# A change to a kernel

A Trainium2 kernel in raw Bass. Each change is traced through the code before it is run; then its result is given, and at the end why.

## The inputs

From the reference program:

~~~python
D_MODEL = 1024
BATCH = 1
SEQ = 256
DEPTH = 2
N_MIXERS = 2
SB_HEADS = 16
SB_HEAD_DIM = D_MODEL // SB_HEADS
SB_BLOCK = 128
RET_HEADS = 4
RET_QK_DIM = D_MODEL // RET_HEADS
RET_V_DIM = 2 * D_MODEL // RET_HEADS
RET_CHUNK = 128
ROPE_BASE = 10000.0
MLP_HIDDEN = 4 * D_MODEL
RMS_EPS = 1e-6
GN_EPS = 1e-6
N_SB_LAYERS = (DEPTH + N_MIXERS - 1) // N_MIXERS
N_RET_LAYERS = DEPTH // N_MIXERS
F32 = jnp.float32
DEPTH_2 = 1
N_META = 16
BLOCK = 128
PAD = BLOCK - N_META
EPS = 1e-6
NEG_INF = -1e30
H_A = 8
DK_A = 128
DV_A = 128
CONV_K = 4
CHUNK = 64
H_B = 8
DH_B = 128
FORGET_BIAS = 2.0
N_KEYS = 128
N_EXPERTS = N_KEYS * N_KEYS
H_P = 8
D_QP = 256
TOPK = 16
PEER_BLOCK = 256
A_QK = H_A * DK_A
A_V = H_A * DV_A
B_W = H_B * DH_B
BRANCH_W = A_V
CONV_CH = 2 * A_QK + A_V
IN_SIZES = (CONV_CH, A_V, H_A, H_A, 3 * B_W, H_B, 2 * D_MODEL)
IN_COLS = 2 * A_QK + 2 * A_V + 2 * H_A + 3 * B_W + H_B + 2 * D_MODEL
_drawn_inputs = setup_inputs
def setup_inputs(seed=0):
    out = dict(first_inputs(seed))
    for name, value in second_inputs(seed + 1).items():
        if name != "x":
            out[name + "_2"] = value
    return out
def setup_inputs(seed=0):
    import zlib
    import numpy as np
    out = dict(_drawn_inputs(seed))
    spreads = {}
    factors = {'norm_mix_2': 4.606,
     'o_norm_a_2': 8.0,
     'q_norm_b_2': 8.0,
     'k_norm_b_2': 8.0,
     'f_bias_2': 4.861,
     'norm_ffn_2': 8.0,
     'peer_wq_2': 4.04,
     'peer_sub_keys_2': 3.98,
     'expert_u_2': 4.446,
     'expert_v_2': 4.003}
    for name, (base, spread) in spreads.items():
        noise = np.random.default_rng([zlib.crc32(name.encode()), seed]).standard_normal(out[name].shape)
        drawn = base * np.exp(spread * noise) if base else spread * noise
        out[name] = jnp.asarray(drawn.astype(out[name].dtype))
    for name, factor in factors.items():
        out[name] = (out[name] * factor).astype(out[name].dtype)
    return out
~~~

## The kernel

This version passes the check below. Parts that the changes do not touch are left out, as marked.

~~~python
from contextlib import ExitStack
import numpy as np
import concourse.bass as bass
from concourse import mybir
F32 = mybir.dt.float32
F32R = mybir.dt.float32r
I32 = mybir.dt.int32
U32 = mybir.dt.uint32
ALU = mybir.AluOpType
ACT = mybir.ActivationFunctionType
AX = mybir.AxisListType.X
P = 128
D = 1024
KD = D // P
S = 256
NT = S // P
# ... lines 17 to 25 left out
KEYS, TOPK, PEER_H = 128, 16, 8
EPS = 1e-6
BANK = 512
BLK = 2048
SLOTS = 2
PARTS = 2
NUV = 16
# ... lines 33 to 40 stand in the diff
ROWS_K = BLK // BANK
LN_EXP = "natural_log_exp_and_others"
TILES = [(0, META), (META, P), (META + P, P)]
AT_ONCE = ("ident", "ones", "from_here", "g_mix0", "g_mix1", "g_mlp0", "g_mlp1", "g_mixer", "g_peer_cols")
FIRST_BLOCK = ("sb_keep", "sb_cap", "cos", "sin", "decay", "g_final")
PEER_ONLY = ("g_peer", "keys", "iota")
# ... lines 47 to 57 left out
def weight_stream(a):
    w_in = a["w_in_2"][0]
    at = np.cumsum([0, CONV_CH, D, H2, H2, CONV_CH, H2, 2 * D])
    sb, ret = a["w_sb_in"][0], a["w_ret_in"][0]
    parts = [
# ... lines 63 to 76 left out
    where, at = {}, 0
# ... lines 78 to 87 left out
    before = (p < f)
# ... lines 89 to 128 left out
        self.sem, self.start, self.total = nc.alloc_semaphore(name), {}, 0
# ... lines 130 to 132 left out
    def at(self, stage, k):
        return self.start[stage] + k
class Steps:
    def __init__(self, nc, name):
        self.sem, self.n = nc.alloc_semaphore(name), 0
    def of(self, ins):
        ins.then_inc(self.sem, 1)
# ... lines 140 to 143 left out
        self.name, self.first, self.n = name, first, n
COLS = (("mlp_up0", 16), ("ret_qk", 8), ("mlp_up1", 16), ("conv", 12), ("branch_b", 4), ("queries", 8))
STREAM = (("sb_v", 4), ("sb_qk", 8), ("sb_out", 4), ("mlp_up0", 16), ("mlp_down0", 16), ("ret_qk", 8), ("ret_vg", 16),
          ("ret_out", 8), ("mlp_up1", 16), ("mlp_down1", 16), ("conv", 12), ("fa_qkv", 12), ("delta_z", 4),
          ("gates", 8), ("branch_a", 4), ("branch_b", 4), ("mix_out", 4), ("queries", 8))
N_BLOCKS = sum(n for _, n in STREAM)
HALVES = {"sb_v": 2, "sb_out": 2, "mlp_down0": 2, "ret_out": 2, "mlp_down1": 2, "mix_out": 2}
# ... lines 151 to 153 left out
HALF_BLOCKS = [(name, s, sub) for name, n in (("fa_qkv", 12), ("delta_z", 4), ("gates", 8), ("branch_a", 4))
# ... lines 155 to 167 left out
ROW_BUFFER, ROW_TURN, ROW_PRIOR = [], [], []
# ... lines 169 to 181 left out
SCORE_BANK = (0, 1, 2, 3, 0, 2, 3, 2)
class Program:
    def __init__(self, nc, ins, out, where):
        self.nc, self.ins, self.out, self.where = nc, ins, out, where
# ... lines 186 to 188 left out
    def place(self, name, shape, dt=F32):
        n = 4 * int(np.prod(shape[1:]))
        t = self.nc.alloc_sbuf_tensor_at(name, shape, dt, offset=self.top)
        self.top += (n + 31) // 32 * 32
        self.most = max(self.most, self.top)
        return t
    def place_constants(self, group):
        t = self.place("sb_" + group, [P, self.ins["constants_" + group].shape[1]])
        for name, (rows, at, n) in self.where[group].items():
            self.C[name] = t[0:rows, at:at + n]
        return t
    def memory(self):
# ... lines 201 to 203 left out
        self.psum = nc.alloc_psum_tensor("banks", [P, 8 * BANK], F32)
        slots = self.top
        self.raw = [self.place(f"weights{s}", [P, BLK]) for s in range(SLOTS)]
        self.w_hi = [self.place(f"weights_hi{s}", [P, BLK], F32R) for s in range(SLOTS)]
        self.w_lo = [self.place(f"weights_lo{s}", [P, BLK], F32R) for s in range(SLOTS)]
# ... lines 209 to 214 left out
        self.rstd = self.place("rstd", [P, 4])
# ... lines 216 to 281 left out
        at = self.top
# ... lines 283 to 298 left out
        at = self.top
# ... lines 300 to 303 left out
        at = self.top
# ... lines 305 to 311 left out
        self.scores = self.place("key_scores", [P, NT, 2 * PEER_H * KEYS])
        self.queries = self.place("queries", [P, 2, 2, S])
        self.pick_from = self.place("pick_from", [P, 2 * KEYS])
        rest = self.top
        self.pick_rest = self.place("pick_rest", [P, 2 * KEYS])
        self.top = rest
        self.hot = self.place("hot", [P, 2, TOPK, TOPK])
        self.best = self.place("best", [P, 2, TOPK])
        self.best_at = self.place("best_at", [P, 2, TOPK], U32)
        self.best_atf = self.place("best_atf", [P, 2, TOPK])
        self.cand_at = self.place("cand_at", [P, TOPK], U32)
# ... lines 323 to 328 stand in the diff
        self.gate = self.place("gate", [P, UNITS, TOPK])
        self.act_in = self.place("act_in", [P, UNITS, TOPK])
        self.coef = self.place("coef", [P, UNITS, TOPK])
        self.diag = self.place("diag", [P, TOPK, P])
        self.uv = [self.place(f"uv_rows{j}", [P, 2 * D]) for j in range(EARLY)]
        self.top = slots
        slots_of = [self.place(f"uv_rows{EARLY + j}", [P, 2 * D]) for j in range(3 * SLOTS)]
        self.ahead = self.uv[EARLY - AHEAD:]
        self.uv = self.uv[:EARLY - AHEAD] + slots_of[:SLOTS] + self.ahead + [slots_of[j] for j in (2, 4, 3, 5)]
# ... lines 338 to 342 left out
    def signals(self):
# ... lines 344 to 346 left out
        self.now_landed = nc.alloc_semaphore("now_landed")
        self.always_landed = nc.alloc_semaphore("always_landed")
        self.first_landed = nc.alloc_semaphore("first_landed")
        self.meta_landed = nc.alloc_semaphore("meta_landed")
        self.peer_landed = nc.alloc_semaphore("peer_landed")
        self.stored = nc.alloc_semaphore("stored")
        self.block_full = [nc.alloc_semaphore(f"block_full{i}") for i in range(SLOTS)]
# ... lines 354 to 360 stand in the diff
        self.st, at = {}, 0
        for name, n in STREAM:
            self.st[name] = Dense(name, at, n)
            at += n
        self.freed_v, self.freed_a = s("cols_banks_freed_by_vector"), s("cols_banks_freed_by_scalar")
# ... lines 366 to 376 left out
        for name, halves in HALVES.items():
# ... lines 378 to 380 left out
        self.rooted = s("roots_made")
# ... lines 382 to 434 left out
                 "back": 3, "A": 3, "T0": 3, "B": 13, "M": 15, "M1": 15, "Z": 15, "T": 15, "ks": 2,
                 "rhs": 2, "pv": 3, "vn": 3, "sp": 2, "po": 2, "state": 2, "out": 2}
        self.d = {n: s("d_" + n) for n in names}
# ... lines 438 to 444 stand in the diff
        self.branch_hi = nc.alloc_semaphore("branch_hi_made")
# ... lines 446 to 452 stand in the diff
            nc.alloc_semaphore(n) for n in ("indices", "neg_top", "gate_exp", "dots", "gelu", "coefs", "diagonals", "rows_added",
                                            "h_final"))
    def attended(self, step, stage, n):
        return self.attention[step].sem, self.attention[step].at(stage, n)
    def bank(self, b, width=BANK):
        return self.psum[:, b * BANK:b * BANK + width]
    def banks(self, first, n, width=BANK):
        return self.psum[:, first * BANK:(first + n) * BANK].rearrange("p (b n) -> p b n", b=n)[:, :, 0:width]
    def sync_blocks(self):
        w, own = self.ins["weights"], N_BLOCKS - AHEAD
        for b in range(own):
            if b == own - 1:
                self.sp.wait_ge(self.rows_done.sem, self.rows_done.at("mix_out", 4))
                self.sync_ahead(own)
                self.sync_ahead(own + 1)
            if b >= SLOTS:
                self.sp.wait_ge(self.lo_made, PARTS * (b - SLOTS + 1))
            self.sp.dma_start(self.raw[b % SLOTS][:, :], w[b]).then_inc(self.block_full[b % SLOTS], 16)
        self.sync_ahead(own + 2)
        self.sync_ahead(own + 3)
    def sync_ahead(self, b):
        j = b - (N_BLOCKS - AHEAD)
        self.sp.dma_start(self.ahead[j][:, :], self.ins["weights"][b]).then_inc(self.ahead_full[j], 16)
    def landing(self, b):
        j = b - (N_BLOCKS - AHEAD)
        if j >= 0:
            return self.ahead[j], (self.ahead_full[j], 16)
        return self.raw[b % SLOTS], (self.block_full[b % SLOTS], 16 * (b // SLOTS + 1))
    def scalar_split(self, b):
        if b >= N_BLOCKS:
            return
        n = BLK // PARTS
        raw, landed = self.landing(b)
        self.act.wait_ge(*landed)
        if b >= SLOTS:
            self.act.wait_ge(self.blocks_read, b - SLOTS + 1)
# ... lines 489 to 513 stand in the diff
        self.pe.matmul(out, wh, xl, start=False, stop=False)
        return self.pe.matmul(out, wl, xh, start=False, stop=last)
    def cols_freed(self, name, s):
        if name in PUT and s % 2 == 0:
            return self.freed_v.sem, self.freed_v.at(name, s // 2 + 1)
        return self.freed_a.sem, self.freed_a.at(name, s // 2 + 1 if name in PUT else s + 1)
    def tensor_cols(self, name, x, width, turned=None, s0=0, s1=None):
        pe, st = self.pe, self.st[name]
        xh, xl = x
        for s in range(s0, s1 or st.n):
            b = st.first + s
            pe.wait_ge(self.lo_made, PARTS * (b + 1))
# ... lines 526 to 536 left out
            mm.then_inc(self.blocks_read, 1)
# ... lines 538 to 543 left out
    def tensor_rows(self, name, n_k, x, turned=None, ready=None, between=None):
        pe, st, halves = self.pe, self.st[name], HALVES[name]
        per_half = n_k // ROWS_K
        for u in range(halves):
            for kb in range(per_half):
                b = st.first + u * per_half + kb
                last = u == halves - 1 and kb == per_half - 1
# ... lines 551 to 558 left out
                pe.wait_ge(self.lo_made, PARTS * (b + 1))
# ... lines 560 to 571 left out
                mm.then_inc(self.blocks_read, 1)
        if turned:
            for t in range(NT):
                pe.wait_ge(self.rows_done.sem, self.rows_done.at(name, NT * (halves - 1) + t + 1))
# ... lines 576 to 603 left out
    def scalar_rows(self, name, turned=None, gain=None):
        st = self.st[name]
        last = st.first + st.n - 1
# ... lines 607 to 611 left out
    def vector_rows(self, name, n_k, evac, turned=None, gain=None):
        st, halves = self.st[name], HALVES[name]
        per_half = n_k // ROWS_K
        for u in range(halves):
            for kb in range(per_half):
                b = st.first + u * per_half + kb
                last = u == halves - 1 and kb == per_half - 1
                if last and turned:
                    self.vector_turned(turned, gain, 0, KD // 2)
                if kb == per_half - 1:
                    self.dve.wait_ge(self.tile0.sem, self.tile0.at(name, u + 1))
                    evac(u, 0, self.rows_bank(name, u, 0)).then_inc(self.rows_done.sem, 1)
                    self.dve.wait_ge(self.blocks_read, b + 1)
# ... lines 625 to 631 stand in the diff
            dve.wait_ge(self.tile0.sem, self.tile0.at(name, u + 1))
            self.add_to_h(u, 0, self.rows_bank(name, u, 0)).then_inc(self.rows_done.sem, 1)
            if u:
                self.vector_turned(turned, gain, 0, KD // 2)
            dve.wait_ge(self.blocks_read, b + u + 1)
# ... lines 637 to 640 left out
    def scalar_turned(self, name, gain, k0, k1):
        for k in range(k0, k1):
            self.act.wait_ge(self.turned.sem, self.turned.at(name, k + 1))
            self.act.activation(self.x[0][:, k, 0:S], self.turned_bank(name, k), ACT.Copy, scale=gain[:, k:k + 1]).then_inc(self.turned_hi.sem, 1)
    def vector_turned(self, name, gain, k0, k1):
        for k in range(k0, k1):
            self.dve.wait_ge(self.turned_hi.sem, self.turned_hi.at(name, k + 1))
            self.dve.scalar_tensor_tensor(self.x[1][:, k, 0:S], self.turned_bank(name, k), gain[:, k:k + 1], self.x[0][:, k, 0:S], ALU.mult,
                                          ALU.subtract).then_inc(self.turned_lo.sem, 1)
# ... lines 650 to 655 left out
    def scalar_put(self, name, dst, width):
        st = self.st[name]
        for s in range(st.n):
            self.act.wait_ge(self.blocks_read, st.first + s + 1)
            self.scalar_split(st.first + s + SLOTS)
            if s % 2 == 1:
                self.act.activation(dst[:, 2 * s:2 * s + 2, :], self.cols_bank(name, s, width), ACT.Copy).then_inc(self.freed_a.sem, 1)
    def vector_put(self, name, dst, width):
        st = self.st[name]
        for s in range(st.n):
            self.dve.wait_ge(self.blocks_read, st.first + s + 1)
            self.vector_split(st.first + s + SLOTS)
            if s % 2 == 0:
                self.dve.tensor_copy(dst[:, 2 * s:2 * s + 2, :], self.cols_bank(name, s, width)).then_inc(self.freed_v.sem, 1)
# ... lines 670 to 681 left out
    def gpsimd_roots(self, name):
        pool, r = self.pool, self.stat
        for t in range(NT):
# ... lines 685 to 690 left out
            pool.tensor_tensor(self.rstd[:, t:t + 1], r[:, 4 + t:5 + t], self.power[:, :], ALU.pow).then_inc(self.rooted.sem, 1)
    def vector_diag(self, name, roots):
        self.dve.wait_ge(self.rooted.sem, self.rooted.at(name, 1))
        self.dve.tensor_scalar(self.diag_root[0][:, :], self.C["ident"][:, :], roots[:, 0:1], None, ALU.mult).then_inc(self.diag_v.sem, 1)
    def scalar_diag(self, name, roots):
        self.act.wait_ge(self.rooted.sem, self.rooted.at(name, 2))
        self.act.activation(self.diag_root[1][:, :], self.C["ident"][:, :], ACT.Copy, scale=roots[:, 1:2]).then_inc(self.diag_a.sem, 1)
# ... lines 698 to 707 left out
    PAIRS = SB_H // 2
# ... lines 709 to 721 left out
        for part in range(4):
# ... lines 723 to 738 left out
        for part in range(4):
            self.tensor_stick_out(1, part)
        self.tensor_turn_rest("sb_out", "mlp0")
    def tensor_stick_block(self, i, part):
        pe, sub, key = self.pe, part % 2, part // 2
        b = self.st["sb_qk"].first + 2 * i + key
        if sub == 0:
            pe.wait_ge(self.lo_made, PARTS * (b + 1))
# ... lines 747 to 753 left out
        if sub:
            mm.then_inc(self.blocks_read, 1)
    def tensor_stick_out(self, kb, part):
        pe, t, u = self.pe, part % 2, part // 2
        b = self.st["sb_out"].first + 2 * kb + u
        if t == 0:
            pe.wait_ge(self.lo_made, PARTS * (b + 1))
# ... lines 761 to 774 left out
        if t == 1:
            mm.then_inc(self.blocks_read, 1)
        if kb == 1 and part == 2:
            self.tensor_turn_first("sb_out", "mlp0")
    def tensor_stick_logits(self, c):
# ... lines 780 to 790 left out
        mm.then_inc(self.attention["scores"].sem, 1)
# ... lines 792 to 812 left out
    def scalar_stick(self):
# ... lines 814 to 817 left out
        act.dma_start(self.t_first[:, :], self.ins["constants_first"]).then_inc(self.first_landed, 16)
# ... lines 819 to 823 left out
        act.activation(self.junk_a[:, 0:S], self.bank(0, S), ACT.Copy, scale=SB_D ** -0.5).then_inc(self.roots_moved.sem, 1)
# ... lines 825 to 827 left out
        for i in range(1, 5):
            c = 2 * (i - 1)
            act.wait_ge(self.blocks_read, qk + 2 * i)
            act.activation(self.sb_qk[:, 8 + c:10 + c, :], self.bank(5).rearrange("p (two n) -> p two n", two=2),
                           ACT.Copy).then_inc(self.sb_put_k, 1)
# ... lines 833 to 842 left out
        last = self.PAIRS - 1
# ... lines 844 to 850 left out
        act.dma_start(self.t_always[:, :], self.ins["constants_always"]).then_inc(self.always_landed, 16)
        act.dma_start(self.meta[:, :], self.ins["meta"]).then_inc(self.meta_landed, 16)
    def scalar_stick_soft(self, c):
        act = self.act
        act.wait_ge(*self.attended("scores", "sb", c + 1))
        if c >= 3:
            act.wait_ge(*self.attended("differences", "sb", c - 2))
        if c == 0:
            act.wait_ge(self.rooted.sem, self.rooted.at("sb", NT))
        z = self.banks(6, 2, 384)
        act.activation(self.sb_z[:, c % 3, :, 0:S], z[:, :, 0:S], ACT.Copy, scale=self.rstd[:, 0:1])
        act.activation(self.sb_z[:, c % 3, :, S:384], z[:, :, S:384], ACT.Copy, scale=self.rstd[:, 1:2]).then_inc(self.attention["moved"].sem, 1)
# ... lines 863 to 869 left out
    def scalar_stick_out(self, c):
        self.act.wait_ge(*self.attended("values", "sb", c + 1))
        self.act.activation(self.sb_o[0][:, c, :], self.bank(2 * (c % 2), S), ACT.Copy).then_inc(self.sb_out_hi, 1)
    def vector_stick(self):
# ... lines 874 to 879 left out
        dve.wait_ge(self.rooted.sem, self.rooted.at("sb", NT))
        for t in range(NT):
            dve.tensor_scalar(self.diag_root[t][:, :], self.C["ident"][:, :], self.rstd[:, t:t + 1], None, ALU.mult).then_inc(self.diag_v.sem, 1)
# ... lines 883 to 905 left out
        last = self.PAIRS - 1
# ... lines 907 to 960 left out
        st = self.st[up]
# ... lines 962 to 976 left out
        st = self.st[up]
# ... lines 978 to 1043 left out
        mm.then_inc(self.attention["scores"].sem, 1)
# ... lines 1045 to 1081 left out
    def scalar_retention(self):
# ... lines 1083 to 1086 left out
        for hd in range(RET_H):
            for gate, dst, func, put in ((0, self.ret_v, ACT.Copy, self.ret_v_put), (1, self.ret_g, ACT.Silu, self.ret_g_put)):
# ... lines 1089 to 1092 left out
                for t in range(NT):
                    act.activation(dst[:, t, self.head_columns(hd)], self.bank(4 + 2 * gate + t), func,
                                   scale=self.rstd[:, t:t + 1]).then_inc(put, 1)
# ... lines 1096 to 1113 left out
        both = self.ret_qk[:, o:o + 4, :].rearrange("p (h two) n -> p h two n", two=2)
# ... lines 1115 to 1128 left out
        dve, st, vg, out = self.dve, self.st["ret_qk"], self.st["ret_vg"].first, self.st["ret_out"].first
# ... lines 1130 to 1215 left out
        dve, st = self.dve, self.st["mlp_down1"]
# ... lines 1217 to 1250 left out
        act, st = self.act, self.st["mlp_down1"]
# ... lines 1252 to 1338 left out
        at = slice(quarter * QUARTER, quarter * QUARTER + H2)
# ... lines 1340 to 1367 left out
    def vector_lam(self, i):
        dve, C, row, step = self.dve, self.C, self.row, self.v_step
        def then(ins):
            step.of(ins)
            dve.wait_ge(step.sem, step.n)
# ... lines 1373 to 1433 left out
        act.activation(squares, squares, ACT.Exp, scale=-0.5).then_inc(self.rms_ready.sem, 1)
    def tensor_conv(self):
        pe, st = self.pe, self.st["conv"]
# ... lines 1437 to 1464 left out
        act, pad, st = self.act, CONV_K - 1, self.st["conv"]
# ... lines 1466 to 1499 left out
    def vector_conv(self):
        dve, pad, st, step = self.dve, CONV_K - 1, self.st["conv"], self.v_step
        w = self.C["conv"].rearrange("p (c k) -> p c k", k=CONV_K)
        for s in range(st.n):
# ... lines 1504 to 1506 left out
            for tap in range(pad):
                for sub in range(2):
# ... lines 1509 to 1512 left out
                    ins = dve.scalar_tensor_tensor(out, x, wt, out, ALU.mult, ALU.add)
# ... lines 1514 to 1532 left out
    def each(self, constant, n, at=0):
# ... lines 1534 to 1549 left out
        name, s, sub = HALF_BLOCKS[i]
        return name, s, sub, self.st[name].first + s
    def fill_made(self, i):
        name, s, sub, b = self.fill(i)
# ... lines 1554 to 1556 left out
        name, s, sub, b = self.fill(i)
# ... lines 1558 to 1573 left out
        name, s, sub, b = self.fill(i)
# ... lines 1575 to 1585 left out
        name, s, sub, b = self.fill(i)
# ... lines 1587 to 1595 left out
    def tensor_delta(self, group):
# ... lines 1597 to 1640 left out
        for lvl in range(1, 7):
            for t in self.active(lvl):
                n, i, half = TILES[t][1], self.level_count(lvl, t), P // 2
# ... lines 1644 to 1663 left out
            for t in self.active(lvl):
                n, i, half = TILES[t][1], self.level_count(lvl, t), P // 2
# ... lines 1666 to 1756 left out
    def vector_delta(self, group):
        dve, d, step = self.dve, self.d, self.v_step
        q, k, v = self.group_qkv(group)
        last = self.d_last
# ... lines 1761 to 1783 left out
        for t, (c, n) in enumerate(TILES):
# ... lines 1785 to 1789 left out
            first = dve.tensor_tensor(at, kk[:, 0:HG * n].rearrange("p (h n) -> p h n", h=HG), self.d_gam[0:n, :, tile], ALU.mult)
# ... lines 1791 to 1796 left out
            dve.tensor_tensor(at, at, self.each("earlier", n), ALU.mult).then_inc(d["masked"].sem, 1)
# ... lines 1798 to 1872 left out
    def tensor_outs(self):
# ... lines 1874 to 1876 left out
        pe.wait_ge(self.fill_moved, 24)
# ... lines 1878 to 1910 left out
    def scalar_branch_hi(self, c):
        heads = slice(2 * c, 2 * c + 2)
        self.act.wait_ge(self.rms_scaled.sem, self.rms_scaled.at("outs", 8 + c + 1))
        self.act.activation(self.branch[0][0][:, heads, :], self.delta_outputs()[:, heads, :], ACT.Copy).then_inc(self.branch_hi, 1)
    def vector_branch_lo(self, c):
        heads = slice(2 * c, 2 * c + 2)
        self.dve.wait_ge(self.branch_hi, c + 1)
        self.dve.tensor_tensor(self.branch[0][1][:, heads, :], self.delta_outputs()[:, heads, :], self.branch[0][0][:, heads, :],
                               ALU.subtract).then_inc(self.branch_lo, 1)
    def vector_outs(self):
# ... lines 1921 to 1927 left out
        for t, (c, n) in enumerate(TILES):
            for half in range(2):
                dve.wait_ge(self.fa_turned, j + 1)
                dve.tensor_copy(self.fa_v[0:n, t, half * 512:half * 512 + 512], self.bank(j)[0:n, :]).then_inc(self.fa_v_put, 1)
# ... lines 1932 to 1951 left out
    def tensor_forgetting(self):
        pe, C = self.pe, self.C
        q, k = self.fa_qkv[:, 0:H2, :], self.fa_qkv[:, H2:2 * H2, :]
        for i in range(H2 + 2):
            if i < H2:
# ... lines 1957 to 1966 left out
                mm.then_inc(self.attention["scores"].sem, 1)
# ... lines 1968 to 1996 left out
    def scalar_forgetting(self):
        act, fs = self.act, self.fa_stat
        for i in range(H2 + 3):
# ... lines 2000 to 2006 left out
            if h >= 0:
                act.wait_ge(*self.attended("outputs", "fa", h + 1))
                act.activation(self.branch[1][0][:, h, 0:S], self.spent(1)[:, h // HG, h % HG, :], ACT.Copy).then_inc(self.branch_hi, 1)
# ... lines 2010 to 2021 left out
    def vector_forgetting(self):
        dve, C, step, fs = self.dve, self.C, self.v_step, self.fa_stat
        for i in range(H2 + 3):
            if 1 <= i <= H2:
# ... lines 2026 to 2029 left out
                dve.tensor_tensor(y, self.bank(FILL_BANK, S), y, ALU.mult).then_inc(self.fill_moved, 1)
            if i < H2:
                dve.wait_ge(*self.attended("scores", "fa", i + 1))
# ... lines 2033 to 2061 left out
            if h >= 0:
                dve.wait_ge(self.branch_hi, 4 + h + 1)
                dve.tensor_tensor(self.branch[1][1][:, h, 0:S], self.spent(1)[:, h // HG, h % HG, :], self.branch[1][0][:, h, 0:S],
                                  ALU.subtract).then_inc(self.branch_lo, 1)
# ... lines 2066 to 2069 left out
        self.tensor_rows("mix_out", KD, self.branch[0], "peer",
                         lambda kb: (self.cols_done_v.sem, self.cols_done_v.at("branch_b", 2 * kb + 2)))
    def scalar_merge(self):
        act, st = self.act, self.st["branch_b"]
        act.activation(self.y[1][:, :, :], self.y[1][:, :, :], ACT.Sigmoid).then_inc(self.gates_b, 1)
        for s in range(st.n):
            self.scalar_split(st.first + s + SLOTS)
            act.wait_ge(self.merged, s + 1)
            if s == 0:
                act.dma_start(self.t_peer[:, :], self.ins["constants_peer"]).then_inc(self.peer_landed, 16)
            act.activation(self.branch[0][0][:, 2 * s:2 * s + 2, :], self.y[0][:, 2 * s:2 * s + 2, :], ACT.Copy).then_inc(self.merged_hi, 1)
        self.scalar_rows("mix_out", "peer", self.C["g_peer_cols"])
    def vector_merge(self):
        dve, y, step, st = self.dve, self.y, self.v_step, self.st["branch_b"]
        self.vector_split(st.first - 1 + SLOTS)
        dve.wait_ge(self.fill_moved, len(HALF_BLOCKS))
        dve.wait_ge(self.gates_b, 1)
        for s in range(st.n):
            at = slice(2 * s, 2 * s + 2)
            dve.wait_ge(self.blocks_read, st.first + s + 1)
            dve.tensor_tensor(y[1][:, at, :], self.cols_bank("branch_b", s, S), y[1][:, at, :], ALU.mult).then_inc(self.y_gated, 1)
            dve.wait_ge(self.y_gated, s + 1)
            dve.tensor_tensor(y[0][:, at, :], y[0][:, at, :], y[1][:, at, :], ALU.add).then_inc(self.merged, 1)
            self.vector_split(st.first + s + SLOTS)
            dve.wait_ge(self.merged_hi, s + 1)
            dve.tensor_tensor(self.branch[0][1][:, at, :], y[0][:, at, :], self.branch[0][0][:, at, :],
                              ALU.subtract).then_inc(self.cols_done_v.sem, 1)
        dve.wait_ge(self.h_normed, 2)
# ... lines 2098 to 2111 stand in the diff
                    mm = pe.matmul(ps[:, o:o + KEYS], self.queries[:, s % 2, j, t * P:(t + 1) * P], keys[:, c * KEYS:(c + 1) * KEYS],
                                   start=True, stop=True)
            mm.then_inc(self.keyed, 1)
        xh, xl = self.x
# ... lines 2116 to 2123 stand in the diff
            w = [y[b % SLOTS][:, :].rearrange("p (k n) -> p k n", k=KD) for y in (self.w_hi, self.w_lo)]
            for sub in range(2):
                f = slice(sub * P, (sub + 1) * P)
                for k in range(KD):
                    if s == 0 and sub == 0:
# ... lines 2129 to 2148 stand in the diff
        if n == UNITS * TOPK - 1:
# ... lines 2150 to 2161 stand in the diff
    def scalar_experts(self):
# ... lines 2163 to 2178 stand in the diff
            if s == 3:
                self.scalar_gate(0)
            if s == 5:
                self.scalar_group(0, 0, 0, FIRST_ROWS)
        scored(st.n - 1)
        self.scalar_gate(1)
        for u in range(UNITS):
            for g, (k0, k1) in enumerate(GROUPS[u]):
# ... lines 2187 to 2194 left out
    def scalar_group(self, u, g, k0, k1):
        act = self.act
        act.wait_ge(self.dots, u * TOPK + k1)
        act.activation(self.coef[:, u, k0:k1], self.act_in[:, u, k0:k1], ACT.Gelu).then_inc(self.gelu, 1)
        act.wait_ge(self.coefs, sum(len(x) for x in GROUPS[:u]) + g + 1)
        for k in range(k0, k1):
            n = u * TOPK + k
            if n >= TOPK and (k % 4 == 0 or k == k0):
                act.wait_ge(self.added, n - TOPK + min(4 - k % 4, k1 - k))
            act.activation(self.diag[:, k, :], self.C["ident"][:, :], ACT.Copy, scale=self.coef[:, u, k:k + 1]).then_inc(self.diags, 1)
    def vector_experts(self):
        dve, st = self.dve, self.st["queries"]
        self.vector_squares("peer", self.tokens[:, 0, :])
# ... lines 2208 to 2226 stand in the diff
                self.vector_choose(1, "halves")
            elif s == 6:
                self.vector_choose(1, "pairs")
                self.vector_choose(1, "index")
            if s == 2:
                dve.wait_ge(self.peer_landed, 16)
                for t in range(NT):
                    dve.wait_ge(self.rooted.sem, self.rooted.at("peer", t + 1))
# ... lines 2235 to 2237 left out
        for u in range(UNITS):
            for g, (k0, k1) in enumerate(GROUPS[u]):
# ... lines 2240 to 2243 left out
                if g == 2 * int(u == 0) and u + NT < UNITS:
                    for part in self.CHOICE:
                        self.vector_choose(u + NT, part)
                if g == 1 and u == UNITS - 1:
                    self.vector_sum(0)
        self.vector_sum(1)
    def vector_sum(self, t):
# ... lines 2251 to 2257 stand in the diff
    CHOICE = ("halves", "pairs", "index")
    def vector_choose(self, u, part):
        dve, step, i, t = self.dve, self.v_step, u // NT, u % NT
        w2 = self.pick_rest
        def then(ins):
            step.of(ins)
            dve.wait_ge(step.sem, step.n)
        def top16(values, rest, val, idx):
            then(dve.max(val[:, 0:8], values))
            step.of(dve.max_index(idx[:, 0:8], val[:, 0:8], values))
            then(dve.match_replace(rest, val[:, 0:8], values, NEG))
# ... lines 2269 to 2276 stand in the diff
        if part == "pairs":
            self.vector_pairs(u, then, top16)
            return
        step.of(dve.tensor_scalar(self.part[:, 0, :], self.cand_at[:, :], 4, None, ALU.logical_shift_right))
        then(dve.tensor_scalar(self.part[:, 1, :], self.cand_at[:, :], TOPK - 1, None, ALU.bitwise_and))
        then(dve.tensor_copy(self.partf[:, :, :], self.part[:, :, :]))
        for j in range(2):
            then(dve.tensor_tensor(self.hot[:, j], self.C["iota"][:, None, :].to_broadcast([P, TOPK, TOPK]),
# ... lines 2285 to 2290 stand in the diff
        dve.tensor_scalar(self.soft[:, u, 0:1], self.cand[:, u, 0:1], -1.0, None, ALU.mult).then_inc(self.neg_top, 1)
    def vector_pairs(self, u, then, top16):
        dve, w, w2 = self.dve, self.pick_from, self.pick_rest
        then(dve.tensor_copy(self.best_atf[:, :, :], self.best_at[:, :, :]))
        then(dve.tensor_tensor(w[:, :].rearrange("p (a b) -> p a b", a=TOPK), self.best[:, 0, :, None].to_broadcast([P, TOPK, TOPK]),
                               self.best[:, 1, None, :].to_broadcast([P, TOPK, TOPK]), ALU.add))
        top16(w[:, :], w2[:, :], self.cand[:, u, :], self.cand_at)
    def vector_dots(self, u, k0, k1):
        dve, t = self.dve, u % NT
        for k in range(k0, k1):
            n = u * TOPK + k
            rows = self.uv[ROW_BUFFER[n]][:, 0:D]
            dve.wait_ge(self.uv_in[ROW_BUFFER[n]], 16 * ROW_TURN[n])
            dve.tensor_tensor_reduce(rows, rows, self.tokens[:, t, :], 1.0, 0.0, ALU.mult, ALU.add,
                                     self.act_in[:, u, k:k + 1]).then_inc(self.dots, 1)
    def vector_coefs(self, u, g, k0, k1):
# ... lines 2307 to 2311 left out
        dve.wait_ge(self.gelu, sum(len(x) for x in GROUPS[:u]) + g + 1)
        dve.scalar_tensor_tensor(self.coef[:, u, k0:k1], self.coef[:, u, k0:k1], self.soft[:, u, 2:3], self.gate[:, u, k0:k1],
                                 ALU.mult, ALU.mult).then_inc(self.coefs, 1)
# ... lines 2315 to 2326 stand in the diff
                elif n in (EARLY + SLOTS, AGAIN + FIRST_ROWS):
                    pool.wait_ge(self.blocks_read, N_BLOCKS - (n < AGAIN))
                if ROW_PRIOR[n] is not None:
# ... lines 2330 to 2335 stand in the diff
        self.sync_blocks()
        rows = self.out.rearrange("o (t p) d -> t p (o d)", p=P)
        for t in range(NT):
            for half in range(2):
                f = slice(half * BANK, (half + 1) * BANK)
                sp.wait_ge(self.final, 2 * t + half + 1)
# ... lines 2342 to 2359 left out
    def scalar_program(self):
        act = self.act
        act.dma_start(self.t_now[:, :], self.ins["constants_now"]).then_inc(self.now_landed, 16)
# ... lines 2363 to 2378 left out
        act.wait_ge(self.rows_done.sem, self.rows_done.at("mix_out", 4))
        self.scalar_experts()
    def vector_program(self):
# ... lines 2382 to 2401 left out
        dve.wait_ge(self.rows_done.sem, self.rows_done.at("mix_out", 4))
# ... lines 2403 to 2434 left out
def kernel(**inputs):
# ... lines 2436 to 2439 left out
    ins = {name: nc.dram_tensor(name, v.shape, mybir.dt.from_np(v.dtype), kind="ExternalInput").ap()
# ... lines 2441 to 2445 left out
~~~

## The check

Each version is built for the chip and then run in the instruction-level simulator with its race detector on. The run must end, and the outputs must be finite and agree with the reference within bounds. A version can fail by a data race, a semaphore race, a deadlock, NaN or inf, wrong values, a read of memory that it has not written, or a refusal by the build. The simulator fills memory that was never written with NaN and refuses most reads of bytes that still belong to an earlier tile. The race detector takes semaphore waits and drains, with what follows from them, as order. Queue order serves between TensorE's matmuls and transposes, except in the row-tile case below; on another engine it does not order a compute instruction's write after an earlier compute instruction's read, whatever the distance. It also counts as data races, when nothing orders them, two engines on one PSUM bank and 32-partition quadrant, reads included; two matmuls from different row tiles of one tiling mode into one bank and quadrant; and two Pool instructions in which different Q7 cores both read or both write the same 16 partitions, the cores being counted from each operand's start partition. A wait on an engine's compute instruction covers its earlier compute instructions. Most reads of SBUF or PSUM bytes last written under another tensor's name are refused, padding included.

## Change 1, to the kernel above

~~~diff
--- before.py
+++ after.py
@@ -33,8 +33,9 @@
 EARLY = 9
 AHEAD = 4
 FIRST_ROWS = 4
+APART = 2
 UNITS = PEER_H * NT
-GROUPS = [((0, 4), (4, 8), (8, 16))] + [((0, 8), (8, 16))] * (UNITS - 2) + [((0, 4), (4, 8), (8, 10), (10, 12), (12, 14), (14, 15), (15, 16))]
+GROUPS = [((0, 4), (4, 8), (8, 16))] + [((0, 8), (8, 16))] * (UNITS - 4) + [((0, 4), (4, 8), (8, 12), (12, 16))] * 2 + [((0, 4), (4, 8), (8, 10), (10, 12), (12, 14), (14, 15), (15, 16))]
 NEG = -1.0e30
 QUARTER = P // 4
 COLS_W = BLK // KD
@@ -323,6 +324,8 @@
         self.part = self.place("part", [P, 2, TOPK], U32)
         self.partf = self.place("partf", [P, 2, TOPK])
         self.half_index = self.place("half_index", [P, 2, TOPK])
+        self.half_twice = self.place("half_index_twice", [P, 2, APART])
+        self.index_apart = self.place("index_apart", [P, 2, APART], I32)
         self.soft = self.place("soft", [P, UNITS, 3])
         self.cand = self.place("top", [P, UNITS, TOPK])
         self.index = self.place("index", [P, UNITS, TOPK], I32)
@@ -354,7 +357,6 @@
         self.ahead_full = [nc.alloc_semaphore(f"block_ahead_full{i}") for i in range(AHEAD)]
         self.hi_made = nc.alloc_semaphore("block_hi_made")
         self.lo_made = nc.alloc_semaphore("block_lo_made")
-        self.lo_by_pool = nc.alloc_semaphore("query_block_lo_halves_by_gpsimd")
         self.blocks_read = nc.alloc_semaphore("blocks_read")
         self.power_set = nc.alloc_semaphore("power_set")
         self.v_step, self.a_step, self.g_step = (Steps(nc, n + "_step") for n in ("vector", "scalar", "gpsimd"))
@@ -438,7 +440,8 @@
         for group in range(2):
             for n, k in names.items():
                 self.d[n].plan(group, k)
-        self.half_made, self.fill_moved = nc.alloc_semaphore("half_blocks_made"), nc.alloc_semaphore("half_blocks_moved")
+        self.first_query = len(HALF_BLOCKS) // 2 + 1
+        self.half_made, self.fill_moved = nc.alloc_semaphore("halves_made"), nc.alloc_semaphore("half_blocks_moved")
         self.z_gated = nc.alloc_semaphore("z_gated")
         self.fa_turned, self.fa_gain = nc.alloc_semaphore("fa_v_turned"), nc.alloc_semaphore("fa_gain")
         self.fa_v_put = nc.alloc_semaphore("fa_v_put")
@@ -446,7 +449,8 @@
         self.branch_lo = nc.alloc_semaphore("branch_lo_made")
         self.y_gated, self.merged = nc.alloc_semaphore("branches_gated"), nc.alloc_semaphore("branches_added")
         self.merged_hi = nc.alloc_semaphore("merged_hi")
-        self.first_half = nc.alloc_semaphore("last_row_first_half")
+        self.v_in = [nc.alloc_semaphore(f"last_v_landed{j}") for j in range(APART)]
+        self.first_half = len(HALF_BLOCKS) // 2 + 2
         self.keyed, self.scored = nc.alloc_semaphore("key_products"), nc.alloc_semaphore("key_scores_moved")
         self.uv_in = [nc.alloc_semaphore(f"uv_landed{j}") for j in range(NUV)]
         (self.indexed, self.neg_top, self.gate_exp, self.dots, self.gelu, self.coefs, self.diags, self.added, self.final) = (
@@ -489,25 +493,22 @@
         for p in range(PARTS):
             f = slice(p * n, (p + 1) * n)
             self.act.activation(self.w_hi[b % SLOTS][:, f], raw[:, f], ACT.Copy).then_inc(self.hi_made, 1)
-    def vector_split(self, b):
+    def vector_split(self, b, parts=range(PARTS)):
         if b >= N_BLOCKS:
             return
         n = BLK // PARTS
-        for p in range(PARTS):
+        for p in parts:
             f = slice(p * n, (p + 1) * n)
             self.dve.wait_ge(self.hi_made, PARTS * b + p + 1)
             self.dve.tensor_tensor(self.w_lo[b % SLOTS][:, f], self.landing(b)[0][:, f], self.w_hi[b % SLOTS][:, f],
                                    ALU.subtract).then_inc(self.lo_made, 1)
-    def vector_split_rest(self, b):
-        f = slice(BLK // PARTS, BLK)
-        self.dve.wait_ge(self.hi_made, PARTS * (b + 1))
-        self.dve.tensor_tensor(self.w_lo[b % SLOTS][:, f], self.landing(b)[0][:, f], self.w_hi[b % SLOTS][:, f],
-                               ALU.subtract).then_inc(self.lo_made, PARTS)
-    def gpsimd_split_first(self, b):
-        f = slice(0, BLK // PARTS)
-        self.pool.wait_ge(self.hi_made, PARTS * b + 1)
+    def gpsimd_split(self, b, p):
+        n = BLK // PARTS
+        f = slice(p * n, (p + 1) * n)
+        self.pool.wait_ge(self.hi_made, PARTS * b + p + 1)
+        self.pool.wait_ge(self.lo_made, PARTS * b + p)
         self.pool.tensor_tensor(self.w_lo[b % SLOTS][:, f], self.landing(b)[0][:, f], self.w_hi[b % SLOTS][:, f],
-                                ALU.subtract).then_inc(self.lo_by_pool, 1)
+                                ALU.subtract).then_inc(self.lo_made, 1)
     def product(self, out, w, x, first, last):
         (wh, wl), (xh, xl) = w, x
         self.pe.matmul(out, wh, xh, start=first, stop=False)
@@ -625,7 +626,8 @@
                     evac(u, 1, self.rows_bank(name, u, 1)).then_inc(self.rows_done.sem, 1)
                 if last and turned:
                     self.vector_turned(turned, gain, KD // 2, KD)
-                self.vector_split(b + SLOTS)
+                if not (last and name == "mix_out"):
+                    self.vector_split(b + SLOTS)
     def vector_rows_by_k(self, name, n_kb, turned, gain):
         dve, b = self.dve, self.st[name].first + 2 * (n_kb - 1)
         for u in range(2):
@@ -2098,14 +2100,24 @@
         self.vector_rows("mix_out", KD, self.add_to_h, "peer", self.C["g_peer_cols"])
     def tensor_experts(self):
         pe, st, keys = self.pe, self.st["queries"], self.C["keys"]
+        def first_scores(j):
+            if j == 0:
+                pe.wait_ge(self.peer_landed, 16)
+                pe.wait_ge(self.freed_v.sem, self.freed_v.at("queries", 1))
+            else:
+                pe.wait_ge(self.freed_a.sem, self.freed_a.at("queries", 1))
+            for t in range(NT):
+                mm = pe.matmul(self.bank(SCORE_BANK[j])[:, t * KEYS:(t + 1) * KEYS], self.queries[:, 0, j, t * P:(t + 1) * P],
+                               keys[:, j * KEYS:(j + 1) * KEYS], start=True, stop=True)
+            mm.then_inc(self.keyed, 1)
         def scores(s):
-            if s == 0:
-                pe.wait_ge(self.peer_landed, 16)
             ps = self.bank(SCORE_BANK[s])
             pe.wait_ge(self.freed_v.sem, self.freed_v.at("queries", s + 1))
             pe.wait_ge(self.freed_a.sem, self.freed_a.at("queries", s + 1))
-            if SCORE_BANK[s] in SCORE_BANK[:s]:
-                pe.wait_ge(self.scored, NT * (max(j for j in range(s) if SCORE_BANK[j] == SCORE_BANK[s]) + 1))
+            if s == 1:
+                pe.wait_ge(self.scored, self.scored_at(0, NT - 1))
+            elif SCORE_BANK[s] in SCORE_BANK[:s]:
+                pe.wait_ge(self.scored, self.scored_at(max(j for j in range(s) if SCORE_BANK[j] == SCORE_BANK[s]), NT - 1))
             for t in range(NT):
                 for j in range(2):
                     o, c = (2 * t + j) * KEYS, 2 * s + j
@@ -2116,8 +2128,6 @@
         for s in range(st.n):
             b = st.first + s
             pe.wait_ge(self.lo_made, PARTS * (b + 1))
-            if s in (2, 3):
-                pe.wait_ge(self.lo_by_pool, s - 1)
             if s >= 2:
                 pe.wait_ge(self.freed_v.sem, self.freed_v.at("queries", s - 1))
                 pe.wait_ge(self.freed_a.sem, self.freed_a.at("queries", s - 1))
@@ -2129,20 +2139,26 @@
                         pe.wait_ge(self.turned_lo.sem, self.turned_lo.at("peer", k + 1))
                     mm = self.product(self.bank(4 + 2 * (s % 2) + sub, S), [y[:, k, f] for y in w],
                                       (xh[:, k, 0:S], xl[:, k, 0:S]), k == 0, k == KD - 1)
+                    if s == 0 and sub == 0 and k == KD - 1:
+                        mm.then_inc(self.half_made, 1)
+                    if s == 0 and sub == 1 and k == 4:
+                        first_scores(0)
             mm.then_inc(self.blocks_read, 1)
             if s == 0:
-                scores(0)
+                first_scores(1)
             elif s >= 2:
                 scores(s - 1)
             if s == st.n - 2:
-                pe.wait_ge(self.scored, NT * 5)
+                pe.wait_ge(self.scored, self.scored_at(4, NT - 1))
                 for k in range(FIRST_ROWS):
                     self.tensor_row(k)
         scores(st.n - 1)
         for n in range(FIRST_ROWS, UNITS * TOPK):
             if n == TOPK:
-                pe.wait_ge(self.scored, NT * PEER_H)
+                pe.wait_ge(self.scored, self.scored_at(PEER_H - 1, NT - 1))
             self.tensor_row(n)
+    def scored_at(self, s, t):
+        return (t + 3 if s == 0 else NT * (s + 1) + t + 1)
     def tensor_row(self, n):
         pe, u, k = self.pe, n // TOPK, n % TOPK
         t = u % NT
@@ -2150,12 +2166,14 @@
             pe.wait_ge(self.diags, n + 1)
         elif k % 2 == 0:
             pe.wait_ge(self.diags, n + 1 + int(k < TOPK - 2 or u < UNITS - 1))
+        if n >= UNITS * TOPK - APART:
+            pe.wait_ge(self.v_in[n - (UNITS * TOPK - APART)], 16)
         for half in range(2):
             f = slice(D + half * BANK, D + (half + 1) * BANK)
             mm = pe.matmul(self.bank(2 * t + half), self.diag[:, k, :], self.uv[ROW_BUFFER[n]][:, f],
                            start=(u < NT and k == 0), stop=(u >= UNITS - NT and k == TOPK - 1), skip_group_check=True)
             if n == UNITS * TOPK - 1 and half == 0:
-                mm.then_inc(self.first_half, 1)
+                mm.then_inc(self.half_made, 1)
         mm.then_inc(self.added, 1)
     def query_bank(self, s, sub):
         return self.bank(4 + 2 * (s % 2) + sub, S)
@@ -2163,16 +2181,25 @@
         act, st = self.act, self.st["queries"]
         self.scalar_squares("peer", self.tokens[:, 1, :])
         def scored(s):
-            act.wait_ge(self.keyed, s + 1)
+            act.wait_ge(self.keyed, s + 2)
             for t in range(NT):
                 act.wait_ge(self.rooted.sem, self.rooted.at("peer", t + 1))
                 act.activation(self.scores[:, t, s * 2 * KEYS:(s + 1) * 2 * KEYS], self.bank(SCORE_BANK[s])[:, t * 2 * KEYS:(t + 1) * 2 * KEYS],
                                ACT.Copy, scale=self.rstd[:, t:t + 1]).then_inc(self.scored, 1)
+        def first_scored(j, t):
+            act.wait_ge(self.keyed, j + 1)
+            act.wait_ge(self.rooted.sem, self.rooted.at("peer", t + 1))
+            act.activation(self.scores[:, t, j * KEYS:(j + 1) * KEYS], self.bank(SCORE_BANK[j])[:, t * KEYS:(t + 1) * KEYS], ACT.Copy,
+                           scale=self.rstd[:, t:t + 1]).then_inc(self.scored, 1)
         for s in range(st.n):
+            if s == 0:
+                first_scored(0, 0)
             act.wait_ge(self.blocks_read, st.first + s + 1)
             act.activation(self.queries[:, s % 2, 1, :], self.query_bank(s, 1), ACT.Copy).then_inc(self.freed_a.sem, 1)
             if s == 0:
-                scored(0)
+                first_scored(1, 0)
+                first_scored(0, 1)
+                first_scored(1, 1)
             self.scalar_split(st.first + s + SLOTS)
             if s >= 2:
                 scored(s - 1)
@@ -2208,19 +2235,20 @@
         for s in range(st.n):
             if s == 7:
                 self.vector_dots(0, FIRST_ROWS, 2 * FIRST_ROWS)
-            dve.wait_ge(self.blocks_read, st.first + s + 1)
+            if s == 0:
+                dve.wait_ge(self.half_made, self.first_query)
+            else:
+                dve.wait_ge(self.blocks_read, st.first + s + 1)
             dve.tensor_copy(self.queries[:, s % 2, 0, :], self.query_bank(s, 0)).then_inc(self.freed_v.sem, 1)
             if s == 0:
-                self.vector_choose(0, "halves")
-            elif s == 1:
-                self.vector_choose(0, "index")
-            if s < 2:
-                self.vector_split_rest(st.first + s + SLOTS)
+                self.vector_split(st.first + 1, (0,))
+                for part in self.CHOICE:
+                    self.vector_choose(0, part)
             else:
+                if s == 1:
+                    dve.wait_ge(self.lo_made, PARTS * (st.first + s + SLOTS))
                 self.vector_split(st.first + s + SLOTS)
-            if s == 0:
-                self.vector_choose(0, "pairs")
-            elif s == 4:
+            if s == 4:
                 self.vector_dots(0, 0, FIRST_ROWS)
             elif s == 5:
                 self.vector_coefs(0, 0, 0, FIRST_ROWS)
@@ -2251,7 +2279,7 @@
         for half in range(2):
             f = slice(half * BANK, (half + 1) * BANK)
             if t == NT - 1 and half == 0:
-                self.dve.wait_ge(self.first_half, 1)
+                self.dve.wait_ge(self.half_made, self.first_half)
             else:
                 self.dve.wait_ge(self.added, (UNITS - NT + t + 1) * TOPK)
             self.dve.tensor_tensor(self.h[:, t, f], self.h[:, t, f], self.bank(2 * t + half), ALU.add).then_inc(self.final, 1)
@@ -2269,8 +2297,11 @@
             then(dve.max(val[:, 8:16], rest))
             then(dve.max_index(idx[:, 8:16], val[:, 8:16], rest))
         if part == "halves":
-            dve.wait_ge(self.scored, NT * i + t + 1)
+            if u:
+                dve.wait_ge(self.scored, self.scored_at(i, t) if i else 2 * NT)
             for j in range(2):
+                if u == 0:
+                    dve.wait_ge(self.scored, j + 1)
                 f = slice(i * 2 * KEYS + j * KEYS, i * 2 * KEYS + (j + 1) * KEYS)
                 top16(self.scores[:, t, f], w2[:, j * KEYS:(j + 1) * KEYS], self.best[:, j, :], self.best_at[:, j, :])
             return
@@ -2285,6 +2316,13 @@
                                    self.partf[:, j, :, None].to_broadcast([P, TOPK, TOPK]), ALU.is_equal))
             then(dve.tensor_tensor(self.hot[:, j], self.hot[:, j], self.best_atf[:, j, None, :].to_broadcast([P, TOPK, TOPK]), ALU.mult))
         then(dve.tensor_reduce(self.half_index[:, :, :], self.hot[:, :, :, :], AX, ALU.add))
+        if u == UNITS - 1:
+            two = self.half_twice
+            then(dve.tensor_scalar(two[:, :, :], self.half_index[:, :, TOPK - APART:TOPK], 2.0, None, ALU.mult))
+            for half in range(2):
+                if half:
+                    then(dve.tensor_scalar(two[:, 1, :], two[:, 1, :], 1.0, None, ALU.add))
+                then(dve.scalar_tensor_tensor(self.index_apart[:, half, :], two[:, 0, :], float(KEYS), two[:, 1, :], ALU.mult, ALU.add))
         dve.scalar_tensor_tensor(self.index[:, u, :], self.half_index[:, 0, :], float(KEYS), self.half_index[:, 1, :], ALU.mult,
                                  ALU.add).then_inc(self.indexed, 1)
         dve.wait_ge(self.indexed, u + 1)
@@ -2315,12 +2353,13 @@
     def gpsimd_experts(self):
         pool = self.pool
         self.gpsimd_roots("peer")
-        for s in range(2):
-            self.gpsimd_split_first(self.st["queries"].first + s + SLOTS)
-        pool.wait_ge(self.lo_by_pool, 2)
+        first = self.st["queries"].first
+        self.gpsimd_split(first + 1, 1)
+        for p in range(PARTS):
+            self.gpsimd_split(first + SLOTS, p)
         for u in range(UNITS):
             pool.wait_ge(self.indexed, u + 1)
-            for k in range(TOPK):
+            for k in range(TOPK - APART if u == UNITS - 1 else TOPK):
                 n = u * TOPK + k
                 if EARLY - AHEAD <= n < EARLY + SLOTS:
                     pool.wait_ge(self.lo_made, PARTS * (N_BLOCKS - AHEAD - SLOTS + n - (EARLY - AHEAD) + 1))
@@ -2330,6 +2369,15 @@
                     pool.wait_ge(self.added, ROW_PRIOR[n] + 1)
                 pool.indirect_dma_start(self.uv[ROW_BUFFER[n]][:, :], None, self.ins["expert_uv"],
                                         bass.IndirectOffsetOnAxis(ap=self.index[:, u, k:k + 1], axis=0)).then_inc(self.uv_in[ROW_BUFFER[n]], 16)
+        halves = self.ins["expert_uv"].rearrange("n (two d) -> (n two) d", two=2)
+        for half in range(2):
+            for j in range(APART):
+                n = UNITS * TOPK - APART + j
+                if half == 0:
+                    pool.wait_ge(self.added, ROW_PRIOR[n] + 1)
+                pool.indirect_dma_start(self.uv[ROW_BUFFER[n]][:, half * D:(half + 1) * D], None, halves,
+                                        bass.IndirectOffsetOnAxis(ap=self.index_apart[:, half, j:j + 1], axis=0)).then_inc(
+                                            self.v_in[j] if half else self.uv_in[ROW_BUFFER[n]], 16)
     def sync_program(self):
         sp = self.sp
         sp.dma_start(self.h[:, :, :], self.ins["x"].rearrange("o (t p) d -> p (o t) d", p=P)).then_inc(self.x_landed, 16)
~~~

### Trace

1. Hunks in order.
- Constants: `APART = 2`; `GROUPS` gives units 14 and 15 finer groups.
- Memory: new `half_twice`, `index_apart` (I32), both [P, 2, 2].
- Signals: `lo_by_pool` removed; `first_query`, `first_half` become counts on `half_made`; new `v_in[0..1]`.
- Splits: `vector_split` takes `parts`; `gpsimd_split` increments `lo_made`.
- `vector_rows`: skips the split after the last `mix_out` block.
- `tensor_experts`: `first_scores(j)` into banks 0 and 1; new `scored_at`; a `half_made` increment.
- `tensor_row`: waits on `v_in`; increments `half_made`.
- `scalar_experts`: `first_scored`; `keyed` wait is `s + 2`.
- `vector_experts`, `vector_sum`, `vector_choose`: new waits; `index_apart` computed.
- `gpsimd_experts`: three splits; the last two rows gathered as halves.

2. `GROUPS` length: 1 + 12 + 2 + 1 = 16 = `UNITS`. All counts use `sum(len(x) for x in GROUPS[:u])`, so they follow. Space grows by two 32-byte placements.

3. `half_made` counts. `HALF_BLOCKS` covers 12 + 4 + 8 + 4 = 32 blocks, and `fill` unpacks (name, s, sub). With two subs per block the length is 64, so `first_query` = 33 and `first_half` = 34. These are right if 32 increments precede, one per block at one of the subs, the other sub using `blocks_read` as in `tensor_stick_block`. The incrementing lines and `fill_made` are left out. The two new increments are on TensorE matmuls, which complete in program order (the Trainium skill, "TensorE: Matmul & The Clock Gate"), each attached to the matmul and not to a nop. The `k == KD - 1`, `sub == 0` matmul is not the one that carries `blocks_read`, so no instruction carries two increments.

4. `lo_made` with two producers. Let Q = the first `queries` block. `mix_out` has blocks Q-4..Q-1; `vector_rows` splits b+2, so Q is split after block Q-2 and Q+1 is now skipped: `lo_made` = 2(Q+1) = 2Q+2.
- VectorE, s = 0: `vector_split(Q+1, (0,))` gives 2Q+3.
- GpSimd `gpsimd_split(Q+1, 1)` waits `lo_made >= 2(Q+1)+1`, gives 2Q+4.
- `gpsimd_split(Q+2, 0)` waits 2Q+4, gives 2Q+5; part 1 waits 2Q+5, gives 2Q+6.
- VectorE, s = 1: waits `PARTS * (Q+3)` = 2Q+6, then splits Q+3 to 2Q+8. s = 5 splits Q+7 = `N_BLOCKS - 1`; s = 6, 7 return.
Can two increments swap? Each hand-over between VectorE and GpSimd waits for the previous count, and VectorE's own increments land in order, so the chain is single. The total equals the old 2·`N_BLOCKS`.

5. Write-after-read on `w_lo`. The write for block b waits `hi_made`, and `scalar_split(b)` waits `blocks_read >= b - 1`, meaning block b-2 has been read by TensorE. This holds for the GpSimd writes too. The removed `pool.wait_ge(lo_by_pool, 2)` held the gathers until the pool splits ended. The gathers into `ahead` and the weight slots keep their own waits on `lo_made` and `blocks_read`. `AHEAD` blocks are Q+4..Q+7, so Q+1..Q+3 land in `raw`; `sync_blocks` waits `lo_made >= 2(b-1)` before overwriting, and step 4 makes that count exact. Consecutive pool splits are separated by a wait on the previous one's increment, all starting at partition 0.

6. Deadlock at s = 0? TensorE: sub 0 increments `half_made`; at sub 1, k = 4, `first_scores(0)` waits `freed_v` queries 1. VectorE waits `half_made >= 33` and copies bank 4, needing nothing later from TensorE; `vector_squares` comes earlier. ScalarE `first_scored(0, 0)` waits `keyed >= 1` and `rooted`; `gpsimd_roots` precedes the splits. `hi_made` for Q+1 comes from `scalar_rows` (left out), as before. ScalarE then waits `blocks_read`, copies bank 5, TensorE runs `first_scores(1)`, `keyed` = 2. `scalar_split(Q+2)` follows the four `first_scored`. TensorE s = 1 needs 2Q+4, supplied by step 4. No cycle appears.

7. PSUM banks. VectorE reads bank 4 while TensorE writes bank 5: different banks. `first_scores(0)` writes bank 0 inside bank 5's open group; its `start=True` clears the bits only of bank 0 (the Trainium skill, "PSUM — Partial Sum Buffer"). Were banks 0 and 1 free? The last earlier readers are VectorE's `branch_b` reads and the turned reads. VectorE's come before its copy that raises `freed_v`; ScalarE's `scalar_turned` reads come before `turned_hi`, which `vector_turned` waits for. Bank 1 additionally follows `freed_a`. ScalarE reads bank 0 after `keyed >= 1`, when both t matmuls are done; the next bank 0 writer is `scores(4)`. `scores(1)` rewrites bank 1 after `scored_at(0, 1)` = 4, all four first reads. Bank 4's next write (s = 2) waits `freed_v` queries 1.

8. `scored` counts. First four increments: (0,0)=1, (1,0)=2, (0,1)=3, (1,1)=4. `scored_at` for s ≥ 1 is 2(s+1)+t+1: s = 1 gives 5, 6; s = 7 gives 17, 18. ScalarE runs `scored(1)` at s = 2, giving 5, 6, which matches. `keyed`: 1, 2, then `scores(s)` gives s+2, matching. `scores(4)` waits `scored_at(0,1)` = 4; `scores(5)` waits `scored_at(2,1)` = 8; `scores(7)` waits 14. Before `tensor_row(0)` the wait is 12: `scored(4)` is done, and banks 0 and 1 are free. At n = 16 the wait is 18. `vector_choose`: u = 0 waits j+1; u = 1 waits 4; u = 2 (i = 1, t = 0) waits 5. Values: `scores[:, t, j*128]` comes from bank j columns t·128, with keys c = j, as before.

9. `index_apart`. `halves` row for expert e is 2e + half, with e = 128a + b. `two` = (2a, 2b); half 0 gives 256a + 2b = 2e; half 1 adds 1. The maximum 32767 is below 32768 rows and exact in fp32. Each step goes through `then`, so the in-place add follows the half-0 read. Both SBUF inputs start at partition 0. The `indexed` increment comes later on VectorE, and GpSimd waits `indexed >= 16` before the gathers.

10. Split gathers for n = 254, 255. Half 0 waits `added >= ROW_PRIOR[n] + 1`; half 1 is issued after both waits on the same sequencer. `ROW_PRIOR` lines are left out; with 16 buffers and 256 rows these have priors. U halves raise `uv_in` by 16, matching `16 * ROW_TURN[n]`. V halves raise their own `v_in[j]`, one per in-flight slot as the Trainium skill's "DMA: Bandwidth & Descriptors" advises, and `tensor_row` waits for 16 before reading columns D..2D. `vector_dots` touches only 0..D, disjoint from the V write. The previous dots on that buffer precede `added` through `diags`.

11. `vector_choose(15)` runs at u = 13, g = 0, so `indexed` reaches 16 without needing rows 254 or 255. The diag waits at groups (8,12), (12,16) ask `added >= n - 16 + 4`, rows of the previous unit.

12. No fault was found in the printed lines. The riskiest new access is VectorE's early read of bank 4, closed by `dve.wait_ge(self.half_made, self.first_query)`, whose base count of 32 rests on left-out lines; next is the shared `lo_made`, closed by `pool.wait_ge(self.lo_made, PARTS * b + p)`. The version is expected to pass.

Verdict before the run: it passes the check (chance of passing: 77 in 100).

### Result

The version passed the check. It also gave the right result on a Trainium2 chip.

## Why change 1 passed

A near version failed with a data race:

~~~text
PsumBankConflict: PSUM bank conflict (core 0): Activation READ(banks) and the earlier PE WRITE(banks) both use PSUM bank 0, partitions 0-31, and nothing orders them: the earlier instruction is PE instruction #7167 and engine Activation is only synchronized with PE instructions through #7166.
Prior Instruction I-8353 :  PE Matmult out=[dt.float32@banks_set+256:[[4096, 128], [1, 128]]] in=[dt.float32@sb_peer_142_set+1024:[[3088, 128], [1, 128]], dt.float32@queries_145_set+128:[[1024, 128], [1, 128]]] start_tensor_calc=True stop_tensor_calc=True tile_size=(128, 128) tile_position=(0, 0)  update:S[key_products]++1
[cut]
~~~

From that version to this one (the hunks that bear on the fault; 11 others are left out):

~~~diff
--- before.py
+++ after.py
@@ -2111,12 +2108,14 @@
                 pe.wait_ge(self.freed_a.sem, self.freed_a.at("queries", 1))
             for t in range(NT):
-                o = (2 * t + j) * KEYS
-                pe.matmul(self.bank(SCORE_BANK[0])[:, o:o + KEYS], self.queries[:, 0, j, t * P:(t + 1) * P], keys[:, j * KEYS:(j + 1) * KEYS],
-                          start=True, stop=True).then_inc(self.keyed, 1)
+                mm = pe.matmul(self.bank(SCORE_BANK[j])[:, t * KEYS:(t + 1) * KEYS], self.queries[:, 0, j, t * P:(t + 1) * P],
+                               keys[:, j * KEYS:(j + 1) * KEYS], start=True, stop=True)
+            mm.then_inc(self.keyed, 1)
         def scores(s):
             ps = self.bank(SCORE_BANK[s])
             pe.wait_ge(self.freed_v.sem, self.freed_v.at("queries", s + 1))
             pe.wait_ge(self.freed_a.sem, self.freed_a.at("queries", s + 1))
-            if SCORE_BANK[s] in SCORE_BANK[:s]:
+            if s == 1:
+                pe.wait_ge(self.scored, self.scored_at(0, NT - 1))
+            elif SCORE_BANK[s] in SCORE_BANK[:s]:
                 pe.wait_ge(self.scored, self.scored_at(max(j for j in range(s) if SCORE_BANK[j] == SCORE_BANK[s]), NT - 1))
             for t in range(NT):
@@ -2183,5 +2182,5 @@
         self.scalar_squares("peer", self.tokens[:, 1, :])
         def scored(s):
-            act.wait_ge(self.keyed, s + 4)
+            act.wait_ge(self.keyed, s + 2)
             for t in range(NT):
                 act.wait_ge(self.rooted.sem, self.rooted.at("peer", t + 1))
@@ -2189,8 +2188,7 @@
                                ACT.Copy, scale=self.rstd[:, t:t + 1]).then_inc(self.scored, 1)
         def first_scored(j, t):
-            act.wait_ge(self.keyed, NT * j + t + 1)
+            act.wait_ge(self.keyed, j + 1)
             act.wait_ge(self.rooted.sem, self.rooted.at("peer", t + 1))
-            f = slice((2 * t + j) * KEYS, (2 * t + j + 1) * KEYS)
-            act.activation(self.scores[:, t, j * KEYS:(j + 1) * KEYS], self.bank(SCORE_BANK[0])[:, f], ACT.Copy,
+            act.activation(self.scores[:, t, j * KEYS:(j + 1) * KEYS], self.bank(SCORE_BANK[j])[:, t * KEYS:(t + 1) * KEYS], ACT.Copy,
                            scale=self.rstd[:, t:t + 1]).then_inc(self.scored, 1)
         for s in range(st.n):
~~~

The easiest place to break was the early scoring of the first query block, where ScalarE reads PSUM while TensorE is still writing scores. The rule, in the check's message and in the Trainium skill, "PSUM — Partial Sum Buffer": two engines must not use one bank and quadrant without order, even on different columns.

This version puts each `j` in its own bank, `self.bank(SCORE_BANK[j])`, and places `mm.then_inc(self.keyed, 1)` after the `t` loop. So `act.wait_ge(self.keyed, j + 1)` covers both matmuls into the bank being read. `first_scored(0, 0)` reads bank 0 while TensorE goes on with the query matmuls into bank 5; `first_scores(1)` writes bank 1 and waits for `freed_a`, which ScalarE raises after that read. Bank 1 is reused by `scores(1)`, which `if s == 1: pe.wait_ge(self.scored, self.scored_at(0, NT - 1))` holds until `scored` is 4.

The near version incremented `keyed` per matmul and kept everything in `SCORE_BANK[0]`. Its `first_scored(0, 0)` waited for `NT * j + t + 1` = 1, only the `t = 0` matmul. The message's I-8353 writes `banks_set+256` from `queries_145_set+128`: `o = (2 * 1 + 0) * KEYS` = 256, the `t = 1`, `j = 0` matmul, one past ScalarE's last synchronized instruction (#7167 against #7166). The read is `first_scored(0, 0)`: every other score read waits for `keyed` to reach 2 or more, which covers that matmul. The columns are disjoint, the bank is shared. By that skill page this raises a collision error on a chip where the two accesses overlap (not run).

The trace in hindsight. Step 7 decided it: "ScalarE reads bank 0 after `keyed >= 1`, when both t matmuls are done", together with the wait of 4 before `scores(1)` rewrites bank 1. Step 8's counts confirm the waits. Step 3 is false in its sum: 12 + 4 + 8 + 4 is 28, not 32, so with two subs per block the length is 56, `first_query` is 29 and `first_half` is 30. The 33 in step 6 and the 32 in step 12 carry the same error. Step 1 misnumbers the units: counted from 0, as in step 11, the finer groups go to units 13 and 14.

Step 3 guessed one earlier increment of `half_made` per block; the pass settles that the code's base, `len(HALF_BLOCKS) // 2`, is right, not the figure 32. Step 6 (`hi_made` for Q+1), step 7 (earlier users of banks 0 and 1) and step 10 (`ROW_PRIOR`) rested on left-out lines, also settled. Step 12 ranked the bank 4 read and `lo_made` as riskiest, while the near version broke at bank 0.

To carry over. When a PSUM read is moved earlier so that it overlaps matmuls, check that its wait covers every matmul that can still write the same bank and quadrant, whatever the columns. A wait for an earlier matmul's increment does not do this while later matmuls that do not wait for the read share the bank and quadrant.
